# A change to a kernel

A Trainium2 kernel in Tile for eight cores. Each change is traced through the code before it is run; then its result is given, and at the end why.

## The inputs

From the reference program:

~~~python
D_MODEL = 1024
BATCH = 1
SEQ = 1024
DEPTH = 1
CHUNK = 64
LEFT_CHUNKS = 8
BAND = LEFT_CHUNKS + 1
N_MEM = 256
D_MIX = D_MODEL
ATT_HEADS = 8
ATT_HEAD_DIM = 64
D_ATT = ATT_HEADS * ATT_HEAD_DIM
CONV_GROUPS = 8
CONV_GROUP_DIM = 64
D_CONV = CONV_GROUPS * CONV_GROUP_DIM
CONV_W = 3
MAX_REL = 256
N_REL = 2 * MAX_REL + 1
D_IN_PROJ = 3 * D_ATT + 3 * D_CONV
X_HEADS = 4
X_HEAD_DIM = 128
D_X = X_HEADS * X_HEAD_DIM
N_EXPERTS = 32
TOP_K = 4
D_FF = D_MODEL
SWIGLU_LIMIT = 7.0
SWIGLU_ALPHA = 1.702
EXPERT_BLOCK = 128
EPS = 1e-6
NEG_INF = -1e30
kernel_name = "hybrid_chunk_attn_shortconv_memxattn_moe"
_drawn_inputs = setup_float32
def setup_float32(seed: int = 0) -> dict:
    key = jax.random.key(0)
    ks = jax.random.split(key, 26)
    f32 = jnp.float32
    def nrm(k, shape, scale):
        return jax.random.normal(k, shape, f32) * scale
    def gain(k, shape):
        return 1.0 + 0.1 * jax.random.normal(k, shape, f32)
    L = DEPTH
    return {
        "x": nrm(ks[0], (BATCH, SEQ, D_MODEL), 1.0),
        "mem": nrm(ks[1], (BATCH, N_MEM, D_MODEL), 1.0),
        "norm_mix_g": gain(ks[2], (L, D_MODEL)),
        "w_in": nrm(ks[3], (L, D_MODEL, D_IN_PROJ), D_MODEL ** -0.5),
        "q_norm_g": gain(ks[4], (L, ATT_HEAD_DIM)),
        "k_norm_g": gain(ks[5], (L, ATT_HEAD_DIM)),
        "rel_bias": nrm(ks[6], (L, ATT_HEADS, N_REL), 0.5),
        "conv_w": nrm(ks[7], (L, CONV_W, D_CONV), 0.5),
        "out_norm_a_g": gain(ks[8], (L, D_ATT)),
        "out_norm_b_g": gain(ks[9], (L, D_CONV)),
        "w_out": nrm(ks[10], (L, D_MIX, D_MODEL), D_MIX ** -0.5),
        "norm_xattn_g": gain(ks[11], (L, D_MODEL)),
        "norm_mem_g": gain(ks[12], (L, D_MODEL)),
        "w_xq": nrm(ks[13], (L, D_MODEL, D_X), D_MODEL ** -0.5),
        "w_xkv": nrm(ks[14], (L, D_MODEL, 2 * D_X), D_MODEL ** -0.5),
        "xq_norm_g": gain(ks[15], (L, X_HEAD_DIM)),
        "xk_norm_g": gain(ks[16], (L, X_HEAD_DIM)),
        "w_xo": nrm(ks[17], (L, D_X, D_MODEL), D_X ** -0.5),
        "norm_ffn_g": gain(ks[18], (L, D_MODEL)),
        "w_router": nrm(ks[19], (L, D_MODEL, N_EXPERTS), D_MODEL ** -0.5),
        "b_router": nrm(ks[20], (L, N_EXPERTS), 0.01),
        "w_gate_up": nrm(ks[21], (L, N_EXPERTS, D_MODEL, 2 * D_FF), D_MODEL ** -0.5),
        "b_gate_up": nrm(ks[22], (L, N_EXPERTS, 2 * D_FF), 0.02),
        "w_down": nrm(ks[23], (L, N_EXPERTS, D_FF, D_MODEL), D_FF ** -0.5),
        "b_down": nrm(ks[24], (L, N_EXPERTS, D_MODEL), 0.02),
    }
def setup_float32(seed=0):
    import zlib
    import numpy as np
    out = dict(_drawn_inputs(seed))
    spreads = {}
    factors = {'b_gate_up': 6.836, 'b_down': 7.877}
    for name, (base, spread) in spreads.items():
        noise = np.random.default_rng([zlib.crc32(name.encode()), seed]).standard_normal(out[name].shape)
        drawn = base * np.exp(spread * noise) if base else spread * noise
        out[name] = __import__('jax').numpy.asarray(drawn.astype(out[name].dtype))
    for name, factor in factors.items():
        out[name] = (out[name] * factor).astype(out[name].dtype)
    return out
def setup_inputs():
    return {k: jnp.asarray(v).astype(jnp.bfloat16) for k, v in setup_float32(0).items()}
~~~

## The kernel

This version passes the check below. Parts that the changes do not touch are left out, as marked.

~~~python
import concourse.bass as bass
from concourse import mybir
from concourse.libnrt import PhysicalAddress, logical_to_physical_core_id
from concourse.replica_groups import get_dma_mask_from_physical
BF = mybir.dt.bfloat16
F32 = mybir.dt.float32
H = mybir.dt.float16
I32 = mybir.dt.int32
U32 = mybir.dt.uint32
ALL = ("core_a", "core_b", "hbm")
A = mybir.AluOpType
AF = mybir.ActivationFunctionType
AX = mybir.AxisListType
GROUPS = [list(range(8))]
EPS = 1e-6
C = 256
NE = 4
def input_shard_spec():
    return {
        "x": (None, ALL, None),
        "rel_bias": (None, ALL, None),
        "conv_w": (None, None, ALL),
        "w_xkv": (None, None, ALL),
        "w_gate_up": (None, ALL, None, None),
        "b_gate_up": (None, ALL, None),
        "w_down": (None, ALL, None, None),
        "b_down": (None, ALL, None),
    }
def kernel(tc, ins, outs):
    nc = tc.nc
    V, S, PE, G = nc.vector, nc.scalar, nc.tensor, nc.gpsimd
# ... lines 32 to 35 left out
    top = stack.enter_context(tc.sbuf_pool(name="top", bufs=1))
    wpool = stack.enter_context(tc.sbuf_pool(name="wpool", bufs=1))
    dr = stack.enter_context(tc.tile_pool(name="dr", bufs=1, space=bass.MemoryType.DRAM))
    p1 = ExitStack()
    a = p1.enter_context(tc.sbuf_pool(name="a", bufs=1))
    b2 = p1.enter_context(tc.sbuf_pool(name="b2", bufs=2))
    ps = p1.enter_context(tc.psum_pool(name="ps", bufs=2))
    R2 = 10
    S.add_instruction(mybir.InstLoadActFuncSet(act_func_set_id=6, name=nc.get_next_instruction_name(), engine=mybir.EngineType.Activation))
    x_own = a.tile([128, 1024], BF, name="x_own")
    nc.sync.dma_start(out=x_own[:], in_=ins["x"][0])
    pid = nc.sync.partition_id()
    w_in_b = a.tile([128, 8, 384], BF, name="w_in_b", tag="w8")
    wi = ins["w_in"][0]
    for slot, g in enumerate((0, 1, 2, 4, 3, 5)):
        nc.sync.dma_start(out=w_in_b[:, :, slot * 64:(slot + 1) * 64],
                          in_=wi[:, bass.ds(pid * 64 + g * 512, 64)].rearrange("(p k) c -> p k c", p=128))
    gm_b = a.tile([128, 2, 8], BF, name="gm_b")
    for i, nm in enumerate(("norm_mix_g", "norm_mem_g")):
        nc.sync.dma_start(out=gm_b[:, i, :], in_=ins[nm][0].rearrange("(p k) -> p k", p=128))
    ones_f = top.tile([128, 128], F32, name="ones_f")
    V.memset(ones_f[:], 1.0)
    ident = top.tile([128, 128], BF, name="ident")
    ident_h = top.tile([128, 128], H, name="ident_h")
    G.affine_select(out=ident_h[:], in_=ones_f[:], pattern=[[-1, 128]], compare_op=A.is_equal, fill=0.0, base=0, channel_multiplier=1)
    G.tensor_copy(ident[:], ident_h[:])
    epst = top.tile([128, 1], F32, name="epst")
    V.memset(epst[:], EPS)
    def rstd(pool, src, scale, name, shape, eps=None, dt=F32, bufs=2):
        t = pool.tile(shape, F32, name=name + "_ln", tag="rs_ln" + str(shape), bufs=1)
        r = pool.tile(shape, dt, name=name + "_rs", tag="rs_rs" + str(shape) + str(dt), bufs=bufs)
        S.activation(t[:], src, AF.Ln, bias=(epst if eps is None else eps)[0:shape[0], :], scale=scale)
        S.activation(r[:], t[:], AF.Exp, scale=-0.5)
        return r
    def transpose_to(dst, src_t, evac, tag="tp"):
        tp = ps.tile([128, 8, 128], H, name="tp", tag="tp")
        for k in range(8):
            PE.transpose(tp[:, k, :], src_t[:, k::8], ident_h[:])
        evac(dst, tp)
    junk = a.tile([128, 1024], H, name="junk")
    hT2 = [a.tile([128, 8, 4, 128], H, name=f"hT{i}", tag=f"hTh{i}") for i in range(2)]
    hTo = b2.tile([128, 8, 128], H, name="hTo", tag="r2", bufs=R2)
    ss = a.tile([128, 2], F32, name="ss")
    S.activation(junk[:, 0:512], x_own[:, 0:512], AF.Square, accum_out=ss[:, 0:1])
    V.scalar_tensor_tensor(junk[:, 512:1024], x_own[:, 512:1024], 1.0, x_own[:, 512:1024], A.mult, A.mult, accum_out=ss[:, 1:2])
    ssum = a.tile([128, 1], F32, name="ssum")
    V.tensor_tensor(ssum[:], ss[:, 0:1], ss[:, 1:2], A.add)
    rx = rstd(b2, ssum[:], 1.0 / 1024, "rx", [128, 1])
    xn = b2.tile([128, 1024], H, name="xn", tag="r2", bufs=R2)
    V.tensor_scalar(xn[:], x_own[:], rx[:], None, A.mult)
    for i in range(2):
        tp = ps.tile([128, 8, 128], H, name="tp", tag="tp")
        for k in range(4):
            PE.transpose(tp[:, k, :], xn[:, 4 * i + k::8], ident_h[:])
        (V.tensor_copy if i == 0 else S.copy)(hTo[:, 4 * i:4 * i + 4, :], tp[:, 0:4, :])
    with tc.collective(replica_groups=GROUPS, shared_outs=[hT2[0][:], hT2[1][:]], sems=2) as cc:
        for i in range(2):
# ... lines 93 to 97 left out
    NOSYNC = mybir.DependencyInfo(mybir.DependencyClass.NoSync, mybir.DependencyReason.SCHED_ONLY)
    def later(i):
        tc.add_manual_dep(i.ins, trig.name, NOSYNC, reason="issue order")
    warm = ps.tile([128, 512], F32, name="warm", tag="mm")
    for _ in range(16):
        PE.matmul(warm[:], lhsT=ident_h[:], rhs=xn[:, 0:512], start=True, stop=True)
    anti = top.tile([128, 128], BF, name="anti")
    G.affine_select(out=anti[:], in_=ones_f[:], pattern=[[1, 128]], compare_op=A.is_equal, fill=0.0, base=-127, channel_multiplier=1)
    ustrict = top.tile([128, 128], BF, name="ustrict")
    G.affine_select(out=ustrict[:], in_=ones_f[:], pattern=[[1, 128]], compare_op=A.is_gt, fill=0.0, base=0, channel_multiplier=-1)
    ones_bf = top.tile([128, 128], BF, name="ones_bf")
    V.memset(ones_bf[:], 1.0)
    ones128 = top.tile([128, 128], BF, name="ones128")
    V.memset(ones128[:], 1.0 / 128)
    blk64 = top.tile([128, 128], BF, name="blk64")
# ... lines 113 to 115 left out
    blk512 = top.tile([128, 128], BF, name="blk512")
# ... lines 117 to 119 left out
    epsy = top.tile([128, 1], F32, name="epsy")
    V.memset(epsy[0:64, :], EPS)
    V.memset(epsy[64:128, :], EPS / 4096)
    iota_c = top.tile([128, C], F32, name="iota_c")
    G.iota(iota_c[:], [[1, C]], base=0, channel_multiplier=0, allow_small_or_imprecise_dtypes=True)
    iota_b = top.tile([128, C], BF, name="iota_b")
    G.tensor_copy(iota_b[:], iota_c[:])
    trash = top.tile([128, 2], F32, name="trash")
    G.iota(trash[:], [[128, 2]], base=1024, channel_multiplier=1, allow_small_or_imprecise_dtypes=True)
    info = top.tile([128, 8, NE, 5], BF, name="info")
    G.iota(info[:, :, :, 0], [[0, 8], [0, NE]], base=0, channel_multiplier=1, allow_small_or_imprecise_dtypes=True)
    G.iota(info[:, :, :, 1], [[128, 8], [0, NE]], base=0, channel_multiplier=0, allow_small_or_imprecise_dtypes=True)
    V.memset(info[:, :, :, 2], 1.0)
    scan01 = top.tile([128, NE, 8], F32, name="scan01")
    V.memset(scan01[:], 1.0)
    V.memset(scan01[:, :, 0:1], 0.0)
    def scale_rows(eng, dst, w, g, n):
        for k in range(n):
            eng.tensor_scalar(dst[:, k, :], w[:, k, :], g[:, k:k + 1], None, A.mult)
    ext = nc.dram_tensor("ext_bias", [768], BF)
    nc.sync.dma_start(out=ext[:][0:384].rearrange("(o n) -> o n", o=1), in_=ins["rel_bias"][0][:, 129:513])
    with nc.allow_non_contiguous_dma(reason="tiny"):
        nc.sync.dma_start(out=ext[:][384:768].rearrange("(o n u) -> o n u", o=1, u=1), in_=bass.AP(ins["rel_bias"], 512, [[1, 1], [0, 384], [1, 1]]))
    ms_t = []
    for i in range(2):
        t = b2.tile([128, 1024], BF, name=f"mem{i}", tag="r2", bufs=R2)
        later(G.memset(t[0:1, 0:1], 0.0))
        nc.sync.dma_start(out=t[:], in_=mem[i * 128:(i + 1) * 128, :])
        ms_t.append(t)
    w_xkv_b = b2.tile([128, 8, 128], BF, name="w_xkv_b", tag="r2", bufs=R2)
    later(G.memset(w_xkv_b[0:1, 0, 0:1], 0.0))
    nc.sync.dma_start(out=w_xkv_b[:], in_=ins["w_xkv"][0].rearrange("(p k) c -> p k c", p=128))
    par_b = a.tile([128, 24], BF, name="par_b")
    later(G.memset(par_b[:], 0.0))
    with nc.allow_non_contiguous_dma(reason="tiny"):
        nc.sync.dma_start(out=par_b[0:64, 16:17], in_=ins["q_norm_g"][0].rearrange("(p o) -> p o", o=1))
        nc.sync.dma_start(out=par_b[64:128, 16:17], in_=ins["k_norm_g"][0].rearrange("(p o) -> p o", o=1))
        nc.sync.dma_start(out=par_b[64:128, 19:22], in_=ins["conv_w"][0].rearrange("w c -> c w"))
        nc.sync.dma_start(out=par_b[:, 17:18], in_=ins["xq_norm_g"][0].rearrange("(p o) -> p o", o=1))
        nc.sync.dma_start(out=par_b[:, 18:19], in_=ins["xk_norm_g"][0].rearrange("(p o) -> p o", o=1))
        nc.sync.dma_start(out=par_b[0:64, 8:16], in_=ins["out_norm_a_g"][0].rearrange("(r p) -> p r", p=64))
        nc.sync.dma_start(out=par_b[64:128, 8:16], in_=ins["out_norm_b_g"][0].rearrange("(r p) -> p r", p=64))
    bias = a.tile([128, 5, 128], BF, name="bias")
    later(G.memset(bias[0:1, :, 0:1], 0.0))
    for j in range(5):
        nc.sync.dma_start(out=bias[:, j, :], in_=bass.AP(ext, 512 - 128 * j, [[1, 128], [1, 128]]))
    par = a.tile([128, 24], F32, name="par")
    g_x, g_o, gqk, gxf, cw = par[:, 0:8], par[:, 8:16], par[:, 16:17], par[:, 17:19], par[:, 19:22]
    bguf = top.tile([128, NE, 16], F32, name="bguf")
    def after(dst, src):
        G.tensor_copy(dst, src)
    w_xq_b = a.tile([128, 8, 512], BF, name="w_xq_b", tag="w8")
    wo = ins["w_out"][0].rearrange("(h r p) n -> h p r n", h=2, p=64)
    w_xo = a.tile([128, 4, 1024], BF, name="w_xo", tag="w8b")
    x3 = top.tile([128, 1024], F32, name="x3")
    h3 = top.tile([128, 1024], H, name="h3")
    bdn = top.tile([128, NE, 8], BF, name="bdn")
    NQ = 4
    CW = 1024 // NQ
    zbufs = [dr.tile([1280, CW], BF, name=f"zbuf{i}") for i in range(NQ)]
    hbuf = dr.tile([1024, 1024], H, name="hbuf")
    zero = a.tile([128, 512], BF, name="zero")
    later(G.memset(zero[:], 0.0))
    wgu_t, wdn_t = [None] * NE, [None] * NE
    def after_act(dst, src):
        S.copy(dst, src)
    def load_gu(e, pool, tag, gate=None, after=after, dyn=None, n=8):
        wg = wgu_t[e] if n < 0 else pool.tile([128, 8, 2048], BF, name=f"wgu{e}", tag=tag)
        ks = range(n) if n > 0 else range(8 + n, 8)
        if gate is not None:
            for k in ks:
                after(wg[0:1, k, 0:1], gate)
        if dyn is None:
            src = ins["w_gate_up"][0, e].rearrange("(p k) n -> p k n", p=128)
        else:
            src = ins["w_gate_up"][0, bass.ds(dyn, 1)].rearrange("o (p k) n -> p (o k) n", p=128)
        for k in ks:
            nc.sync.dma_start(out=wg[:, k, :], in_=src[:, k, :])
        wgu_t[e] = wg
        return wg
    def load_dn(e, pool, tag, gate=None, after=after, dyn=None, n=4):
        wd = wdn_t[e] if n < 0 else pool.tile([128, 8, 1024], BF, name=f"wdn{e}", tag=tag)
        ks = range(0, 2 * n, 2) if n > 0 else range(8 + 2 * n, 8, 2)
        if gate is not None:
            for k in ks:
                after(wd[0:1, k, 0:1], gate)
        if dyn is None:
            src = ins["w_down"][0, e].rearrange("(p k) n -> p k n", p=128)
        else:
            src = ins["w_down"][0, bass.ds(dyn, 1)].rearrange("o (p k) n -> p (o k) n", p=128)
        for k in ks:
            nc.sync.dma_start(out=wd[:, k:k + 2, :], in_=src[:, k:k + 2, :])
        wdn_t[e] = wd
        return wd
    gz = a.tile([128, 1], F32, name="gz")
    V.tensor_scalar(gz[:], hTo[:, 7, 0:1], 0.0, None, A.mult)
    gm = a.tile([128, 2, 8], F32, name="gm")
    V.tensor_scalar(gm[:].rearrange("p i k -> p (i k)"), gm_b[:].rearrange("p i k -> p (i k)"), gz[:], None, A.add)
    g_mix, g_mem = gm[:, 0, :], gm[:, 1, :]
    w_in = a.tile([128, 8, 384], H, name="w_in", tag="w6")
    w_xkv = a.tile([128, 8, 128], H, name="w_xkv")
    scale_rows(V, w_in, w_in_b, g_mix, 8)
    mss = a.tile([128, 2], F32, name="mss")
    later(G.memset(bguf[0:1, 0, 0:1], 0.0))
    later(G.memset(w_xq_b[0:1, 0, 0:1], 0.0))
    later(G.memset(w_xo[0:1, 0, 0:1], 0.0))
    nc.sync.dma_start(out=w_xq_b[:], in_=ins["w_xq"][0].rearrange("(p k) c -> p k c", p=128))
    nc.sync.dma_start(out=w_xo[:], in_=ins["w_xo"][0].rearrange("(h p) n -> p h n", p=128))
    g_ffn = a.tile([128, 1024], BF, name="g_ffn")
    later(G.memset(g_ffn[0:1, 0:1], 0.0))
    g_xb = a.tile([128, 1024], BF, name="g_xb")
    later(G.memset(g_xb[0:1, 0:1], 0.0))
    nc.sync.dma_start(out=g_xb[:], in_=bass.AP(ins["norm_xattn_g"], 0, [[0, 128], [1, 1024]]))
    nc.sync.dma_start(out=g_ffn[:], in_=bass.AP(ins["norm_ffn_g"], 0, [[0, 128], [1, 1024]]))
    w_r = a.tile([128, 8, 32], BF, name="w_r")
    later(G.memset(w_r[0:1, 0, 0:1], 0.0))
    nc.sync.dma_start(out=w_r[:], in_=ins["w_router"][0].rearrange("(p k) c -> p k c", p=128))
    b_r = a.tile([128, 32], BF, name="b_r")
    later(G.memset(b_r[0:1, 0:1], 0.0))
    nc.sync.dma_start(out=b_r[:], in_=bass.AP(ins["b_router"], 0, [[0, 128], [1, 32]]))
    G.dma_start(out=bguf[:], in_=ins["b_gate_up"][0].rearrange("e (p c) -> p e c", p=128))
    gk = a.tile([128, 1], F32, name="gk")
    V.tensor_scalar(gk[:], hT2[1][:, 0, 0, 0:1], 0.0, None, A.mult)
    V.tensor_scalar(par[:], par_b[:], gk[:], None, A.add)
    qn = b2.tile([128, 1024], H, name="qn", tag="r2", bufs=R2)
    kn = b2.tile([128, 1024], H, name="kn", tag="r2", bufs=R2)
    vcg = b2.tile([128, 1024], H, name="vcg", tag="r2", bufs=R2)
    bgs = b2.tile([128, 1024], H, name="bgs", tag="r2", bufs=R2)
    u = a.tile([128, 1026], H, name="u")
    cdiag = a.tile([128, 3, 128], H, name="cdiag")
    vtok = b2.tile([128, 8, 128], H, name="vtok", tag="r2", bufs=R2)
    yT = a.tile([128, 1024], H, name="yT")
    AB = [ps.tile([128, 2, 512], F32, name="AB", tag="big") for _ in range(2)]
    Cc = [ps.tile([128, 512], F32, name="Cc", tag="mm") for _ in range(2)]
    def proj(kh, hf, ms=(0, 1, 2)):
        for m in ms:
            dst = {0: AB[hf][:, 0, :], 1: AB[hf][:, 1, :], 2: Cc[hf][:]}[m]
            for k in range(4):
                PE.matmul(dst, lhsT=w_in[:, 4 * kh + k, m * 128:(m + 1) * 128], rhs=hT2[kh][:, 4 * hf:4 * hf + 4, k, :], start=kh == 0 and k == 0, stop=kh == 1 and k == 3, skip_group_check=True)
    HF = [slice(hf * 512, hf * 512 + 512) for hf in range(2)]
    hi = slice(64, 128)
    msqs, rs, hms, sps, pts, pTs, yps = {}, {}, [], {}, {}, {}, {}
    def square(hf):
        sq = b2.tile([128, 512], BF, name="sq", tag="sq")
        S.activation(sq[:], AB[hf][:, 0, :], AF.Square)
        msqs[hf] = sq
    def meansq(hf):
        msq = ps.tile([128, 512], F32, name="msq", tag="tp")
        PE.matmul(msq[:], lhsT=blk64[:], rhs=msqs[hf][:], start=True, stop=True)
        rs[hf] = rstd(b2, msq[:], 1.0, "rqk", [128, 512], bufs=1)
    def evac_b(hf):
        S.copy(bgs[hi, HF[hf]], Cc[hf][0:64, :])
    def evac_v(hf):
        V.tensor_copy(vcg[:, HF[hf]], AB[hf][:, 1, :])
    def evac_u(hf):
        V.scalar_tensor_tensor(u[hi, 2 + hf * 512:514 + hf * 512], Cc[hf][hi, :], 1.0 / 64, vcg[hi, HF[hf]], A.mult, A.mult)
    def evac_qk(hf):
        V.scalar_tensor_tensor(qn[0:64, HF[hf]], AB[hf][0:64, 0, :], gqk[0:64, :], rs[hf][0:64, :], A.mult, A.mult)
        V.scalar_tensor_tensor(kn[0:64, HF[hf]], AB[hf][hi, 0, :], gqk[hi, :], rs[hf][hi, :], A.mult, A.mult)
    def vtr(hf):
        tp = ps.tile([128, 8, 128], H, name="tpv", tag="tp")
        for i in range(4):
            tb = 4 * hf + i
            PE.transpose(tp[:, i, :], vcg[:, tb * 128:(tb + 1) * 128], ident_h[:])
        V.tensor_copy(vtok[:, 4 * hf:4 * hf + 4, 0:64], tp[:, 0:4, 0:64])
    def mem_sq(i):
        S.activation(junk[:], ms_t[i][:], AF.Square, bias=gz[:], accum_out=mss[:, i:i + 1])
    def mem_norm():
        mrs = rstd(b2, mss[:], 1.0 / 1024, "rm", [128, 2])
        for i in range(2):
            hm = b2.tile([128, 1024], H, name="hm", tag="r2", bufs=R2)
            V.tensor_scalar(hm[:], ms_t[i][:], mrs[:, i:i + 1], None, A.mult)
            hms.append(hm)
    def nkj(b):
        nk = min(b, 4) + 1
        return nk, 5 - nk
    def scores(b):
        nk, j0 = nkj(b)
        if b == 1:
            sp = (sps["t"], 512)
        else:
            t = ps.tile([128, 1024], F32, name="sp", tag="big")
            sps["t"] = t
            sp = (t, 0)
        t, o = sp
        sps[b] = sp
        q_b = qn[:, b * 128:(b + 1) * 128]
        at = lambda j, n=1: t[:, o + (j - j0) * 128:o + (j - j0 + n) * 128]
        for j in range(j0, 5):
            first = (j - j0) % 4 == 0
            PE.matmul(at(j), lhsT=bias[:, j, :], rhs=anti[:], start=first, stop=False, skip_group_check=True)
        kb = (b - nk + 1) * 128
        n1 = min(nk, 4)
        PE.matmul(at(j0, n1), lhsT=q_b, rhs=kn[:, kb:kb + n1 * 128], start=False, stop=True, skip_group_check=True)
        if nk == 5:
            PE.matmul(at(4), lhsT=q_b, rhs=kn[:, b * 128:(b + 1) * 128], start=False, stop=True, skip_group_check=True)
    def soft(b):
        nk, j0 = nkj(b)
        t, o = sps[b]
        src = t[:, o:o + nk * 128]
        negm = b2.tile([128, 1], F32, name="negm", tag="negm", bufs=3)
        V.tensor_reduce(negm[:], src, AX.X, A.max, negate=True)
        pt = b2.tile([128, 640], H, name="pt", tag="pt", bufs=3)
        S.activation(pt[:, 0:nk * 128], src, AF.Exp, bias=negm[:])
        pts[b] = pt
    def ptr(b):
        nk, j0 = nkj(b)
        tp = ps.tile([128, 1024], H, name="tpp", tag="tp")
        for j in range(nk):
            PE.transpose(tp[:, j * 128:(j + 1) * 128], pts[b][:, j * 128:(j + 1) * 128], ident_h[:])
        pT = b2.tile([128, 640], H, name="pT", tag="pT")
        V.tensor_copy(pT[:, 0:nk * 128], tp[:, 0:nk * 128])
        pTs[b] = pT
    def pv(b):
        nk, j0 = nkj(b)
        yp = ps.tile([128, 128], F32, name="yp", tag="mm")
        for j in range(nk):
            PE.matmul(yp[:], lhsT=vtok[:, b - nk + 1 + j, :], rhs=pTs[b][:, j * 128:(j + 1) * 128], start=j == 0, stop=j == nk - 1)
        yps[b] = yp
    def fin_l(b):
        ld = b2.tile([64, 128], F32, name="ld", tag="ld")
        S.activation(ld[:], yps[b][hi, :], AF.Ln)
        S.activation(ld[:], ld[:], AF.Exp, scale=-1.0)
        sps[b] = ld
    def fin(b):
        V.tensor_tensor(yT[0:64, b * 128:(b + 1) * 128], yps[b][0:64, :], sps[b][:], A.mult)
    def conv(hf):
        cvp = ps.tile([128, 512], F32, name="cvp", tag="mm")
        for w in range(3):
            PE.matmul(cvp[:], lhsT=cdiag[:, w, :], rhs=u[:, hf * 512 + w:hf * 512 + w + 512], start=w == 0, stop=w == 2)
        V.tensor_tensor(yT[hi, HF[hf]], cvp[hi, :], bgs[hi, HF[hf]], A.mult)
    hmT = [b2.tile([128, 8, 128], H, name=f"hmT{i}", tag="r2", bufs=R2) for i in range(2)]
    kvm = a.tile([128, 256], H, name="kvm")
    def mem_tr(i):
        transpose_to(hmT[i][:], hms[i], lambda d, t: S.copy(d, t[:]))
    def mem_kv(i):
        kvp = ps.tile([128, 128], F32, name="kvp", tag="mm")
        for k in range(8):
            PE.matmul(kvp[:], lhsT=w_xkv[:, k, :], rhs=hmT[i][:, k, :], start=k == 0, stop=k == 7)
        S.copy(kvm[:, i * 128:(i + 1) * 128], kvp[:])
    att = ExitStack()
    att.enter_context(tc.manual_schedule(engines={PE.engine, V.engine, S.engine}))
    V.tensor_scalar(gqk[0:64, :], gqk[0:64, :], 0.125, None, A.mult)
    V.memset(bias[0:64, 4, 0:64], -1e30)
    V.memset(bias[64:128, 0, 64:128], -1e30)
    V.memset(qn[64:128, :], 0.0)
    V.memset(kn[64:128, :], 0.0)
    V.memset(u[0:64, :], 0.0)
    V.memset(u[64:128, 0:2], 0.0)
    V.memset(vtok[:, :, 64:128], 1.0)
    proj(0, 0)
    proj(1, 0, (0,))
    mem_sq(0)
    square(0)
    proj(1, 0, (1,))
    evac_v(0)
    proj(1, 0, (2,))
    meansq(0)
    evac_b(0)
    evac_u(0)
    evac_qk(0)
    mem_sq(1)
    proj(0, 1)
    vtr(0)
    scores(0)
    scores(1)
    soft(0)
    soft(1)
    proj(1, 1, (0,))
    square(1)
    mem_norm()
    ptr(0)
    proj(1, 1, (1,))
    meansq(1)
    evac_v(1)
    proj(1, 1, (2,))
    evac_b(1)
    evac_qk(1)
    ptr(1)
    pv(0)
    vtr(1)
    scores(2)
    pv(1)
    evac_u(1)
    for w in range(3):
        G.tensor_scalar(cdiag[:, w, :], ident_h[:], cw[:, w:w + 1], None, A.mult)
    G.tensor_tensor(w_xkv[:], w_xkv_b[:], g_mem.unsqueeze(2).to_broadcast([128, 8, 128]), A.mult)
    w_out = []
    for n in range(2):
        t = a.tile([128, 8, 512], BF, name=f"w_out{n}", tag=f"hTh{n}")
        after(t[0:1, 0, 0:1], w_xq_b[0:1, 0, 0:1])
        after(t[64:65, 0, 0:1], w_xq_b[64:65, 0, 0:1])
        for q in range(2):
            nc.sync.dma_start(out=t[64 * q:64 * q + 64, :, :], in_=wo[q][:, :, n * 512:(n + 1) * 512])
        w_out.append(t)
    load_gu(0, wpool, "wguA", w_out[1][0:1, 0, 0:1])
    for b in range(2, 8):
        fin_l(b - 2)
        soft(b)
        if b > 2:
            ptr(b - 1)
        if b < 7:
            scores(b + 1)
        if b > 2:
            pv(b - 1)
        fin(b - 2)
        if b == 2 or b == 3:
            mem_tr(b - 2)
        if b == 3 or b == 4:
            mem_kv(b - 3)
            conv(b - 3)
        if b == 4:
            kva = a.tile([128, 8, 256], H, name="kva")
            with tc.collective(replica_groups=GROUPS, shared_outs=[kva[:]], sems=1) as cc:
                inc = cc.remote_dma_broadcast_einops(kva[:], kvm[:], remote_sem=cc.sems[0], repeat="R p f -> S p R f")
                cc.wait_inc(cc.sems[0], inc, acquire=[kva[:]])
    ptr(7)
    fin_l(6)
    fin(6)
    pv(7)
    fin_l(7)
    fin(7)
    att.close()
    gx = a.tile([128, 1], F32, name="gx")
    V.tensor_scalar(gx[:], gxf[:, 0:1], gxf[:, 1:2], 128.0 ** -0.5, A.mult, A.mult)
    knx = a.tile([128, 4, 256], H, name="knx")
    vx = a.tile([128, 8, 128], H, name="vx")
    def memory_keys():
        ksq = b2.tile([128, 4, 256], BF, name="ksq", tag="r2", bufs=R2)
        S.activation(ksq[:], kva[:, 0:4, :], AF.Square)
        for i in range(2):
            kms = ps.tile([128, 512], F32, name="kms", tag="mm")
            PE.matmul(kms[:], lhsT=ones128[:], rhs=ksq[:, 2 * i:2 * i + 2, :], start=True, stop=True)
            r = rstd(b2, kms[:], 1.0, "rk", [128, 512], bufs=1)
            V.tensor_tensor(knx[:, 2 * i:2 * i + 2, :].rearrange("p h m -> p (h m)"), kva[:, 2 * i:2 * i + 2, :].rearrange("p h m -> p (h m)"), r[:], A.mult)
        tp = ps.tile([128, 8, 128], H, name="tpx", tag="tp")
        for hh in range(4):
            for i in range(2):
                PE.transpose(tp[:, hh * 2 + i, :], kva[:, 4 + hh, i * 128:(i + 1) * 128], ident_h[:])
        V.tensor_copy(vx[:], tp[:])
        return ksq[:, 2:4, :]
    Y = a.tile([128, 8, 128], H, name="Y")
# ... lines 462 to 464 left out
    warm = ps.tile([128, 2, 512], F32, name="warm2", tag="big")
    def keep_warm(rhs, n):
        for _ in range(n):
            PE.matmul(warm[:, 0, :], lhsT=(ident if rhs.dtype == BF else ident_h)[:], rhs=rhs, start=True, stop=True)
    keep_warm(memory_keys(), 9)
    ysq = b2.tile([128, 8, 128], BF, name="ysq", tag="r2", bufs=R2)
    V.tensor_tensor(ysq[:, 0:4, :], Y[:, 0:4, :], Y[:, 0:4, :], A.mult)
    S.activation(ysq[:, 4:8, :], Y[:, 4:8, :], AF.Square)
    gateY = Y[0:1, 0, 0:1]
    load_gu(1, wpool, "wguB", gateY)
    load_dn(0, wpool, "wdnA", gateY)
    G.tensor_scalar(zero[0:1, 0:1], gateY, 0.0, None, A.mult)
    after(bdn[0:1, 0, 0:1], gateY)
    with nc.allow_non_contiguous_dma(reason="tiny"):
        nc.sync.dma_start(out=bdn[:], in_=ins["b_down"][0].rearrange("e (m p) -> p e m", p=128))
    for i in range(NQ):
        nc.sync.dma_start(out=zbufs[i][:].rearrange("(k p) n -> p k n", p=128), in_=zero[:, 0:CW].unsqueeze(1).to_broadcast([128, 10, CW]))
    yms = ps.tile([128, 128], F32, name="yms", tag="mm")
    for rr in range(8):
        PE.matmul(yms[:], lhsT=blk512[:], rhs=ysq[:, rr, :], start=rr == 0, stop=rr == 7)
    ry = rstd(b2, yms[:], 1.0, "ry", [128, 128], epsy, dt=F32)
    Yn = b2.tile([128, 8, 128], H, name="Yn", tag="r2", bufs=R2)
    mix = ps.tile([128, 2, 512], F32, name="mix", tag="big")
    for rr in range(8):
        V.scalar_tensor_tensor(Yn[:, rr, :], Y[:, rr, :], g_o[:, rr:rr + 1], ry[:], A.mult, A.mult)
    for n in range(2):
        PE.matmul(mix[:, n, :], lhsT=ident[:], rhs=x_own[:, n * 512:(n + 1) * 512], start=True, stop=False)
        for rr in range(8):
            PE.matmul(mix[:, n, :], lhsT=Yn[:, rr, :], rhs=w_out[n][:, rr, :], start=False, stop=rr == 7)
    keep_warm(Yn[:, 4:8, :], 12)
    x2 = b2.tile([128, 1024], F32, name="x2", tag="r4", bufs=1)
    xg32 = b2.tile([128, 1024], F32, name="xg32", tag="xg32", bufs=1)
    def norm_rows(res, nm, gain, dst, copy):
        s1 = b2.tile([128, 2], F32, name=nm + "s2", tag="nrs2")
        for n in range(2):
            h = slice(n * 512, (n + 1) * 512)
            S.activation(junk[:, h], res[:, n, :], AF.Square, accum_out=s1[:, n:n + 1])
            V.tensor_tensor(xg32[:, h], res[:, n, :], gain[:, h], A.mult)
        st = b2.tile([128, 1], F32, name=nm + "s", tag="nrs")
        V.tensor_scalar(st[:], s1[:, 0:1], 1.0 / 1024, EPS, A.mult, A.add)
        r = rstd(b2, s1[:, 1:2], 1.0 / 1024, nm, [128, 1], st)
        V.tensor_scalar(dst[:, 0:512], xg32[:, 0:512], r[:], None, A.mult)
        S.activation(dst[:, 512:1024], xg32[:, 512:1024], AF.Copy, scale=r[:])
        V.tensor_copy(copy[:].rearrange("p (n d) -> p n d", n=2), res[:])
    h2 = b2.tile([128, 1024], H, name="h2", tag="r2", bufs=R2)
    norm_rows(mix, "r2", g_xb, h2, x2)
    h2T = b2.tile([128, 8, 128], H, name="h2T", tag="r2", bufs=R2)
    def split_copy(d, t):
        V.tensor_copy(d[:, 0:4, :], t[:, 0:4, :])
        S.copy(d[:, 4:8, :], t[:, 4:8, :])
    transpose_to(h2T, h2, split_copy)
    xqp = ps.tile([128, 512], F32, name="xqp", tag="mm")
# ... lines 517 to 519 left out
    x2p = a.tile([128, 2, 1024], BF, name="x2p", tag="w6")
    G.tensor_copy(x2p[:, 0, :], x2[:])
    G.tensor_tensor(x2p[:, 1, :], x2[:], x2p[:, 0, :], A.subtract)
    qsq = a.tile([128, 4], F32, name="qsq")
    qx = a.tile([128, 4, 128], H, name="qx")
# ... lines 525 to 530 left out
    tp = ps.tile([128, 8, 128], H, name="tpq", tag="tp")
    for hh in range(4):
        PE.transpose(tp[:, hh, :], qx[:, hh, :], ident_h[:])
    qxT = a.tile([128, 4, 128], H, name="qxT")
    V.tensor_scalar(qxT[:], tp[:, 0:4, :], gx[:], None, A.mult)
    sx = ps.tile([128, 4, 256], F32, name="sx", tag="big")
    px = b2.tile([128, 4, 256], H, name="px", tag="r2", bufs=R2)
    mx = a.tile([128, 4], F32, name="mx")
    dx = a.tile([128, 4], F32, name="dx")
    rdx = a.tile([128, 4], F32, name="rdx")
    tp = ps.tile([128, 8, 128], H, name="tpm", tag="tp")
    pxT = b2.tile([128, 8, 128], H, name="pxT", tag="r2", bufs=R2)
    ox = ps.tile([128, 4, 128], F32, name="ox", tag="mm")
    oxT = a.tile([128, 4, 128], H, name="oxT")
    for hh in range(4):
        PE.matmul(sx[:, hh, :], lhsT=qxT[:, hh, :], rhs=knx[:, hh, :], start=True, stop=True)
    keep_warm(qxT[:], 7)
    for hh in range(4):
        V.tensor_reduce(mx[:, hh:hh + 1], sx[:, hh, :], AX.X, A.max, negate=True)
        V.tensor_tensor(mx[:, hh:hh + 1], mx[:, hh:hh + 1], rq[:, hh:hh + 1], A.mult)
        S.activation(px[:, hh, :], sx[:, hh, :], AF.Exp, bias=mx[:, hh:hh + 1], scale=rq[:, hh:hh + 1], accum_out=dx[:, hh:hh + 1])
    for hh in range(4):
        V.reciprocal(rdx[:, hh:hh + 1], dx[:, hh:hh + 1])
        V.tensor_scalar(px[:, hh, :], px[:, hh, :], rdx[:, hh:hh + 1], None, A.mult)
        for i in range(2):
            PE.transpose(tp[:, hh * 2 + i, :], px[:, hh, i * 128:(i + 1) * 128], ident_h[:])
        (V.tensor_copy if hh % 2 == 0 else S.copy)(pxT[:, 2 * hh:2 * hh + 2, :], tp[:, 2 * hh:2 * hh + 2, :])
    for hh in range(4):
        for i in range(2):
            PE.matmul(ox[:, hh, :], lhsT=vx[:, hh * 2 + i, :], rhs=pxT[:, hh * 2 + i, :], start=i == 0, stop=i == 1)
        (V.tensor_copy if hh % 2 == 1 else S.copy)(oxT[:, hh, :], ox[:, hh, :])
    xo = ps.tile([128, 2, 512], F32, name="xo", tag="big")
    for n in range(2):
        for i in range(2):
            PE.matmul(xo[:, n, :], lhsT=ident[:], rhs=x2p[:, i, n * 512:(n + 1) * 512], start=i == 0, stop=False)
        for hh in range(4):
            PE.matmul(xo[:, n, :], lhsT=oxT[:, hh, :], rhs=w_xo[:, hh, n * 512:(n + 1) * 512], start=False, stop=hh == 3)
    norm_rows(xo, "r3", g_ffn, h3, x3)
    gates = top.tile([128, 8, NE], F32, name="gates")
    gall = top.tile([128, 8, NE], F32, name="gall")
    with tc.collective(replica_groups=GROUPS, shared_outs=[hbuf[:], gall[:]], sems=2) as cc:
        inc = cc.remote_dma_broadcast_einops(hbuf[:], h3[:], remote_sem=cc.sems[0], repeat="R p f -> S (R p) f")
        cc.wait_inc(cc.sems[0], inc, acquire=[hbuf[:]])
        h3T = b2.tile([128, 8, 128], H, name="h3T", tag="r2", bufs=R2)
        transpose_to(h3T, h3, split_copy)
        lgp = ps.tile([128, 32], F32, name="lgp", tag="mm")
        for k in range(8):
            PE.matmul(lgp[:], lhsT=h3T[:, k, :], rhs=w_r[:, k, :], start=k == 0, stop=k == 7)
        lg = a.tile([128, 32], F32, name="lg")
        V.tensor_tensor(lg[:], lgp[:], b_r[:], A.add)
        t8 = a.tile([128, 8], F32, name="t8")
        V.max(t8[:], lg[:])
        nm8 = a.tile([128, 1], F32, name="nm8")
        V.tensor_scalar(nm8[:], t8[:, 0:1], -1.0, None, A.mult)
        ex = a.tile([128, 32], F32, name="ex")
        S.activation(ex[:], lg[:], AF.Exp, bias=nm8[:])
        gmr = a.tile([128, 32], F32, name="gmr")
        gs = a.tile([128, 1], F32, name="gs")
# ... lines 589 to 593 left out
    gsent = top.tile([128, 1], F32, name="gsent")
# ... lines 595 to 601 left out
    for i in range(2):
        for lst, nm in ((gT, "gt"), (sT, "st"), (lT, "lt")):
            t = m1.tile([128, C], BF, name=f"{nm}{i}")
            G.memset(t[:], 0.0)
            lst.append(t)
        t = m1.tile([128, 8, C], BF, name=f"yTe{i}")
# ... lines 608 to 610 left out
    NB = C // 128
# ... lines 612 to 614 left out
    bdnf = m1.tile([128, NE, 8], F32, name="bdnf")
    V.tensor_copy(bdnf[:], bdn[:])
    V.tensor_scalar(bguf[:, :, 1::2], bguf[:, :, 1::2], 1.0, None, A.add)
    msk = m1.tile([128, 8, NE], BF, name="msk")
    V.tensor_scalar(msk[:], gall[:], 0.0, None, A.is_gt)
    mflat = msk[:].rearrange("p r e -> p (r e)")
    rt = psr.tile([128, 512], F32, name="rt")
    totp = rt[:, 0:32].rearrange("p (r e) -> p r e", r=8)
    PE.matmul(totp.rearrange("p r e -> p (r e)"), lhsT=ones_bf[:], rhs=mflat, start=True, stop=True)
    intra = rt[:, 32:64].rearrange("p (r e) -> p r e", r=8)
    PE.matmul(intra.rearrange("p r e -> p (r e)"), lhsT=ustrict[:], rhs=mflat, start=True, stop=True)
    tot = m1.tile([128, NE, 8], F32, name="tot")
    V.tensor_copy(tot[:], totp.rearrange("p r e -> p e r"))
    incl = m1.tile([128, NE, 8], F32, name="incl")
    V.tensor_tensor_scan(incl[:].rearrange("p e r -> p (e r)"), scan01[:].rearrange("p e r -> p (e r)"), tot[:].rearrange("p e r -> p (e r)"), 0.0, A.mult, A.add)
    pcnt = m1.tile([1, 1], I32, name="pcnt")
    pmax = m1.tile([1, 1], F32, name="pmax")
    V.tensor_reduce(pmax[:], incl[0:1, :, 7], AX.X, A.max)
    V.tensor_scalar(pcnt[:], pmax[:], float(C - 1), None, A.add)
    V.tensor_scalar(pcnt[:], pcnt[:], C.bit_length() - 1, None, A.arith_shift_right)
    V.tensor_scalar(pcnt[:], pcnt[:], -1, 0, A.add, A.max)
    npass = nc.values_load(pcnt[0:1, 0:1], min_val=0, max_val=1024 // C - 1)
    base = m1.tile([128, NE, 8], F32, name="base")
    V.tensor_tensor(base[:], incl[:], tot[:], A.subtract)
    pos = base
    V.scalar_tensor_tensor(pos[:], intra.rearrange("p r e -> p e r"), 1.0, base[:], A.add, A.add)
    V.tensor_tensor(pos[:], pos[:], msk[:].rearrange("p r e -> p e r"), A.mult)
    V.tensor_scalar(pos[:], pos[:], -1.0, None, A.add)
    V.tensor_copy(info[:, :, :, 3], gall[:])
    ghi = m1.tile([128, 8, NE], F32, name="ghi")
    V.tensor_copy(ghi[:], info[:, :, :, 3])
    V.tensor_tensor(info[:, :, :, 4], gall[:], ghi[:], A.subtract)
    def slot_tables(e, pool, idp, sfx="", pos=pos):
        oh = ohp.tile([128, 8, C], BF, name="oh", tag="oh")
# ... lines 649 to 653 left out
        idf5 = pool.tile([128, NB, 5], F32, name="idf5", tag="idf5")
        V.tensor_copy(idf5[:].rearrange("p b c -> p (b c)"), idp)
        tok = pool.tile([128, NB], F32, name="tok", tag="tok")
        V.tensor_tensor(tok[:], idf5[:, :, 0], idf5[:, :, 1], A.add)
        idg = pool.tile([128, NB], U32, name="idg", tag=f"idg{e}{sfx}")
        V.tensor_copy(idg[:], tok[:])
        inv = pool.tile([128, NB], F32, name="inv", tag="inv")
        V.tensor_scalar(inv[:], idf5[:, :, 2], -1.0, -1.0, A.mult, A.subtract)
        V.tensor_tensor(inv[:], inv[:], trash[:, 0:NB], A.mult)
        V.tensor_tensor(inv[:], inv[:], tok[:], A.add)
        ids = pool.tile([128, NB], U32, name="ids", tag=f"ids{e}{sfx}")
        V.tensor_copy(ids[:], inv[:])
        gsl = pool.tile([128, NB], F32, name="gsl", tag=f"gsl{e}{sfx}")
# ... lines 667 to 669 left out
    def gather(idg, bk, pool, bufs=4, tag="xg"):
        xg = pool.tile([128, 1024], H, name="xg", tag=tag, bufs=bufs)
        gathered.append(G.indirect_dma_start(out=xg[:], out_offset=None, in_=hbuf[:], in_offset=bass.IndirectOffsetOnAxis(ap=idg[:, bk:bk + 1], axis=0)))
        return xg
    def behind_gather(dst, src):
        cp = G.tensor_copy(dst, src)
        tc.add_manual_dep(cp.ins, gathered[-1].ins.name, NOSYNC, reason="issue order")
    def load_x(xg_l, psm, behind=None):
        xgT = m2.tile([128, 8, C], BF, name="xgT", tag="xgT")
        for bk in range(NB):
            xg = xg_l[bk]
            tp = psm.tile([128, 8, 128], H, name="tpe", tag="tp")
            for k in range(8):
                t = PE.transpose(tp[:, k, :], xg[:, k::8], ident_h[:])
                if behind is not None and k == 0:
                    tc.add_manual_dep(t.ins, behind[0].ins.name, NOSYNC, reason="issue order")
            (V.tensor_copy if bk % 2 == 1 and behind is None else S.copy)(xgT[:, :, bk * 128:(bk + 1) * 128], tp[:])
        return xgT
    def gate_up(e, j, wg, xgT, actT, psm, dyn=True):
        gl = psm.tile([128, 2, C], F32, name="gl", tag="gl", bufs=3)
# ... lines 690 to 704 left out
    def down(e, m, wd, actT, yt, psm, dyn=True):
        yp = psm.tile([128, C], F32, name="ype", tag="ype")
        p = (lambda ap: ap.shape_from_register(rP[e])) if dyn else (lambda ap: ap)
        v = (lambda ap: ap.shape_from_register(rV[e])) if dyn else (lambda ap: ap)
        for j in range(8):
            lhsT = wd[:, j, m * 128:(m + 1) * 128] if dyn else wd[:, j, bass.ds(m * 128, 128)]
            PE.matmul(p(yp[:]), lhsT=lhsT, rhs=p(actT[:, j, :]), start=j == 0, stop=j == 7)
        y, bd = (yt[:, m, :], bdnf[:, e, m:m + 1]) if dyn else (yt[:, bass.ds(m, 1), :].rearrange("p m c -> p (m c)"), bdnf[:, e, bass.ds(m, 1)])
        V.tensor_scalar(v(y), v(yp[:]), 1.0 / 1.702, bd, A.mult, A.add)
    NM = 8 // NQ
    SYNC = mybir.DependencyInfo(mybir.DependencyClass.Sync, mybir.DependencyReason.DATA)
    writes = [[] for _ in range(NQ)]
    def rows():
        return m2.tile([128, 1024], BF, name="yr", tag="yr", bufs=3)
    def put(tab, yt, qs, psm, free=True, yrs=None):
        idg, ids, gsl = tab
        new = {q: [] for q in qs}
        for bk in range(NB):
            tp = psm.tile([128, 8, 128], BF, name="tpy", tag="tp")
# ... lines 724 to 728 left out
            for q in qs:
# ... lines 730 to 732 left out
                for p_ in writes[q]:
                    tc.add_manual_dep(w.ins, p_.name, SYNC, reason="adds of an earlier expert to these rows")
# ... lines 735 to 744 left out
    def load_regs(e, engs, src=None):
        cn = cnt[0:1, e:e + 1]
        if src is not None:
            cnl = m1.tile([1, 1], I32, name="cnl")
# ... lines 749 to 761 left out
    if True:
        if True:
# ... lines 764 to 766 left out
            with none.Else():
                posx = m1.tile([128, NE, 8], F32, name="posx")
                V.tensor_copy(posx[:], pos[:])
                rot = m1.tile([128, 16], F32, name="rot")
                def rotate(parts):
                    n = parts[0].shape[1:]
                    tv = rot[:, 0:n[0]]
                    V.tensor_copy(tv, parts[0])
                    for i in range(NE - 1):
                        V.tensor_copy(parts[i], parts[i + 1])
                    V.tensor_copy(parts[NE - 1], tv)
                with tc.For_i(0, npass):
                    V.tensor_scalar(posx[:], posx[:], float(-C), None, A.add)
                    with tc.For_i(0, NE) as ex_i:
# ... lines 781 to 784 left out
                        actT = m2.tile([128, 8, C], BF, name="actT", tag="actT")
# ... lines 786 to 800 left out
    wm = psm.tile([128, 512], F32, name="wm", tag="ype")
    def keep_busy(n, cols):
        for _ in range(n):
            PE.matmul(wm[:, 0:cols], lhsT=ident_h[:], rhs=h3[:, 0:cols], start=True, stop=True)
    c3 = m1.tile([1, 2], F32, name="c3")
    V.tensor_scalar(c3[:, 0:1], tabs[0][2][0:1, 0:1], 0.0, 3.0, A.mult, A.add)
    cnt = m1.tile([1, NE], I32, name="cnt")
# ... lines 808 to 820 left out
    for e in range(NE):
        actT = m2.tile([128, 8, C], BF, name="actT", tag="actT")
# ... lines 823 to 845 left out
    zr = wpool.tile([128, 2, NQ, 8, CW], BF, name="zr", tag="wguB")
    zin, rall = [zr[:, 0, q] for q in range(NQ)], [zr[:, 1, q] for q in range(NQ)]
    e = NE - 1
    res = m1.tile([128, 1024], BF, name="res")
    yrs = [rows() for _ in range(NB)]
    with tc.collective(replica_groups=GROUPS, shared_outs=[*zin, *rall], sems=2 * NQ + 2) as cc:
        for q in range(NQ):
# ... lines 853 to 858 left out
            for trig in list(nc.cur_bb.bb.instructions)[n0:]:
                for p_ in writes[q]:
                    tc.add_manual_dep(trig, p_.name, SYNC, reason="every block of the last expert")
            cc.wait_inc(cc.sems[q], inc, acquire=[zin[q]])
        for q in range(NQ):
            cols = slice(q * CW, (q + 1) * CW)
            fp = psm.tile([128, CW], F32, name="fp", tag="ype")
# ... lines 866 to 868 left out
        for arm in tc.SwitchCoreId([mybir.EngineType.Pool, mybir.EngineType.SP], n=128):
# ... lines 870 to 881 left out
            if rank != 0:
                cc.wait_inc(cc.sems[2 * NQ], NQ * masks[rank].bit_count(), acquire_for_writing=[res[:]], block_collective=True)
        cc.wait_inc(cc.sems[2 * NQ + 1], NQ * nc.gpsimd.remote_dma_broadcast_local_sem_inc, acquire_for_writing=[z_[:] for z_ in zbufs], block_collective=True)
    stack.close()
~~~

## The check

Each version is built for the chip and then run in the instruction-level simulator with its race detector on. The run must end, and the outputs must be finite and agree with the reference within bounds. A version can fail by a data race, a semaphore race, a deadlock, NaN or inf, wrong values, a read of memory that it has not written, or a refusal by the build. The simulator fills memory that was never written with NaN and refuses most reads of bytes that still belong to an earlier tile. Tile gives a tile its slot at its first write; tiles of one tag take their slots in the order in which the code first writes them, while other ready work may be reordered; a deadlock over slots is found when the kernel is built.

## Change 1, to the kernel above

~~~diff
--- before.py
+++ after.py
@@ -161,8 +161,7 @@
         nc.sync.dma_start(out=par_b[64:128, 8:16], in_=ins["out_norm_b_g"][0].rearrange("(r p) -> p r", p=64))
     bias = a.tile([128, 5, 128], BF, name="bias")
     later(G.memset(bias[0:1, :, 0:1], 0.0))
-    for j in range(5):
-        nc.sync.dma_start(out=bias[:, j, :], in_=bass.AP(ext, 512 - 128 * j, [[1, 128], [1, 128]]))
+    nc.sync.dma_start(out=bias[:], in_=bass.AP(ext, 0, [[1, 128], [128, 5], [1, 128]]))
     par = a.tile([128, 24], F32, name="par")
     g_x, g_o, gqk, gxf, cw = par[:, 0:8], par[:, 8:16], par[:, 16:17], par[:, 17:19], par[:, 19:22]
     bguf = top.tile([128, NE, 16], F32, name="bguf")
@@ -240,7 +239,6 @@
     G.dma_start(out=bguf[:], in_=ins["b_gate_up"][0].rearrange("e (p c) -> p e c", p=128))
     gk = a.tile([128, 1], F32, name="gk")
     V.tensor_scalar(gk[:], hT2[1][:, 0, 0, 0:1], 0.0, None, A.mult)
-    V.tensor_scalar(par[:], par_b[:], gk[:], None, A.add)
     qn = b2.tile([128, 1024], H, name="qn", tag="r2", bufs=R2)
     kn = b2.tile([128, 1024], H, name="kn", tag="r2", bufs=R2)
     vcg = b2.tile([128, 1024], H, name="vcg", tag="r2", bufs=R2)
@@ -251,7 +249,7 @@
     yT = a.tile([128, 1024], H, name="yT")
     AB = [ps.tile([128, 2, 512], F32, name="AB", tag="big") for _ in range(2)]
     Cc = [ps.tile([128, 512], F32, name="Cc", tag="mm") for _ in range(2)]
-    def proj(kh, hf, ms=(0, 1, 2)):
+    def proj(kh, hf, ms=(2, 0, 1)):
         for m in ms:
             dst = {0: AB[hf][:, 0, :], 1: AB[hf][:, 1, :], 2: Cc[hf][:]}[m]
             for k in range(4):
@@ -298,7 +296,7 @@
         if b == 1:
             sp = (sps["t"], 512)
         else:
-            t = ps.tile([128, 1024], F32, name="sp", tag="big")
+            t = ps.tile([128, 512], F32, name="sp2", tag="tp") if b == 2 else ps.tile([128, 1024], F32, name="sp", tag="big")
             sps["t"] = t
             sp = (t, 0)
         t, o = sp
@@ -307,7 +305,7 @@
         at = lambda j, n=1: t[:, o + (j - j0) * 128:o + (j - j0 + n) * 128]
         for j in range(j0, 5):
             first = (j - j0) % 4 == 0
-            PE.matmul(at(j), lhsT=bias[:, j, :], rhs=anti[:], start=first, stop=False, skip_group_check=True)
+            PE.matmul(at(j), lhsT=bias[:, 4 - j, :], rhs=anti[:], start=first, stop=False, skip_group_check=True)
         kb = (b - nk + 1) * 128
         n1 = min(nk, 4)
         PE.matmul(at(j0, n1), lhsT=q_b, rhs=kn[:, kb:kb + n1 * 128], start=False, stop=True, skip_group_check=True)
@@ -344,7 +342,7 @@
     def fin(b):
         V.tensor_tensor(yT[0:64, b * 128:(b + 1) * 128], yps[b][0:64, :], sps[b][:], A.mult)
     def conv(hf):
-        cvp = ps.tile([128, 512], F32, name="cvp", tag="mm")
+        cvp = ps.tile([128, 512], F32, name="cvp", tag="tp")
         for w in range(3):
             PE.matmul(cvp[:], lhsT=cdiag[:, w, :], rhs=u[:, hf * 512 + w:hf * 512 + w + 512], start=w == 0, stop=w == 2)
         V.tensor_tensor(yT[hi, HF[hf]], cvp[hi, :], bgs[hi, HF[hf]], A.mult)
@@ -359,48 +357,47 @@
         S.copy(kvm[:, i * 128:(i + 1) * 128], kvp[:])
     att = ExitStack()
     att.enter_context(tc.manual_schedule(engines={PE.engine, V.engine, S.engine}))
-    V.tensor_scalar(gqk[0:64, :], gqk[0:64, :], 0.125, None, A.mult)
-    V.memset(bias[0:64, 4, 0:64], -1e30)
-    V.memset(bias[64:128, 0, 64:128], -1e30)
     V.memset(qn[64:128, :], 0.0)
     V.memset(kn[64:128, :], 0.0)
     V.memset(u[0:64, :], 0.0)
     V.memset(u[64:128, 0:2], 0.0)
     V.memset(vtok[:, :, 64:128], 1.0)
     proj(0, 0)
-    proj(1, 0, (0,))
+    proj(1, 0)
     mem_sq(0)
+    evac_b(0)
     square(0)
-    proj(1, 0, (1,))
+    proj(0, 1, (2,))
+    meansq(0)
     evac_v(0)
-    proj(1, 0, (2,))
-    meansq(0)
-    evac_b(0)
+    V.tensor_scalar(par[:], par_b[:], gk[:], None, A.add)
+    V.tensor_scalar(gqk[0:64, :], gqk[0:64, :], 0.125, None, A.mult)
     evac_u(0)
+    mem_sq(1)
+    proj(0, 1, (0, 1))
     evac_qk(0)
-    mem_sq(1)
-    proj(0, 1)
+    V.memset(bias[0:64, 0, 0:64], -1e30)
+    V.memset(bias[64:128, 4, 64:128], -1e30)
     vtr(0)
     scores(0)
     scores(1)
     soft(0)
     soft(1)
-    proj(1, 1, (0,))
+    mem_norm()
+    proj(1, 1)
+    evac_b(1)
     square(1)
-    mem_norm()
     ptr(0)
-    proj(1, 1, (1,))
+    ptr(1)
     meansq(1)
+    pv(0)
+    scores(2)
     evac_v(1)
-    proj(1, 1, (2,))
-    evac_b(1)
+    soft(2)
     evac_qk(1)
-    ptr(1)
-    pv(0)
+    evac_u(1)
     vtr(1)
-    scores(2)
     pv(1)
-    evac_u(1)
     for w in range(3):
         G.tensor_scalar(cdiag[:, w, :], ident_h[:], cw[:, w:w + 1], None, A.mult)
     G.tensor_tensor(w_xkv[:], w_xkv_b[:], g_mem.unsqueeze(2).to_broadcast([128, 8, 128]), A.mult)
@@ -412,27 +409,28 @@
         for q in range(2):
             nc.sync.dma_start(out=t[64 * q:64 * q + 64, :, :], in_=wo[q][:, :, n * 512:(n + 1) * 512])
         w_out.append(t)
-    load_gu(0, wpool, "wguA", w_out[1][0:1, 0, 0:1])
-    for b in range(2, 8):
+    scores(3)
+    fin_l(0)
+    fin(0)
+    for b in range(3, 8):
         fin_l(b - 2)
         soft(b)
-        if b > 2:
-            ptr(b - 1)
+        ptr(b - 1)
+        fin(b - 2)
         if b < 7:
             scores(b + 1)
-        if b > 2:
-            pv(b - 1)
-        fin(b - 2)
-        if b == 2 or b == 3:
-            mem_tr(b - 2)
+        pv(b - 1)
         if b == 3 or b == 4:
-            mem_kv(b - 3)
             conv(b - 3)
-        if b == 4:
+            mem_tr(b - 3)
+        if b == 4 or b == 5:
+            mem_kv(b - 4)
+        if b == 5:
             kva = a.tile([128, 8, 256], H, name="kva")
             with tc.collective(replica_groups=GROUPS, shared_outs=[kva[:]], sems=1) as cc:
                 inc = cc.remote_dma_broadcast_einops(kva[:], kvm[:], remote_sem=cc.sems[0], repeat="R p f -> S p R f")
                 cc.wait_inc(cc.sems[0], inc, acquire=[kva[:]])
+            load_gu(0, wpool, "wguA", w_out[1][0:1, 0, 0:1])
     ptr(7)
     fin_l(6)
     fin(6)
~~~

### Trace

1. The hunks, in diff order.
 - Bias load: five DMAs from `ext` become one with source pattern `[[1, 128], [128, 5], [1, 128]]`, filling `bias` [128, 5, 128].
 - The `par` write on V leaves its old place and reappears inside the manual schedule.
 - `proj` default order becomes (2, 0, 1), so `Cc` is first written before `AB`.
 - `scores(2)` takes a [128, 512] F32 tile of tag "tp", not "big".
 - `scores` reads `bias[:, 4 - j, :]`.
 - `conv` moves from tag "mm" to "tp".
 - The prologue is reordered: the two bias memsets move and swap block index, and `soft(2)` and `scores(3)` come earlier.
 - The loop starts at b=3, `fin` precedes `pv`, and `mem_tr`, `mem_kv`, the `kva` collective and `load_gu(0)` move.

2. Is the bias content the same? Before, block j held `ext[512 - 128j + p + c]`. Now block i holds `ext[p + 128i + c]`, so block 4 - j holds `ext[p + 512 - 128j + c]`, which is equal. The largest index is 127 + 512 + 127 = 766, below 768. Elements 0..383 and 384..767 come from the two earlier `ext` writes, and this DMA spans both; the old j=2 read, 256..510, also crossed 384. The destination takes its partitions from dim 0 with a 640-element row, and no element is named twice. The masks move from 4 to 0 (`bias[0:64, 0, 0:64]`) and from 0 to 4, matching `4 - j`. They stand after the DMA and before `scores(0)` in program order. Index, mask and range agree.

3. Does anyone read `par` before its new write? Its views are `gqk`, `cw`, `g_o`, `gxf` and `g_x`. The first reads in the new order are `V.tensor_scalar(gqk[0:64, :], ...)`, directly after the write, and then `evac_qk(0)`. `evac_u(0)` reads only `Cc`, `vcg` and a constant. `cdiag` reads `cw` on G further down; `gx` and `g_o` follow `att.close()`. `par_b` is wholly memset before its DMAs, and `gk` is still computed earlier. The in-place scaling by 0.125 runs once. No reader is stranded.

4. PSUM size: "tp" is 1024 fp16 = 2 KiB, one bank, times 2. "mm" is one bank times 2, and "big" two banks times 2. That makes 8 banks. The new `sp2` is 512 × 4 = 2 KiB and `cvp` also 2 KiB, so the total stays 8.

5. Accumulation in `sp2`: b=2 gives nk=3, j0=2, using columns 0..383. `first` holds for j=2 only. The Trainium skill's PSUM page says that a `first_mm` matmul clears the written bits of the whole bank on the quadrants it writes; M=128 covers all four. Blocks j=3 and 4 therefore overwrite, and the q·k matmul over 384 columns adds. `scores(3)` has 512 columns with one start, and `scores(1)` sits at offset 512, the other bank of the b=0 tile. In `proj`, each of the three destinations has its own bank and is started only at kh=0, k=0, so splitting `proj(0, 1)` around `meansq(0)` disturbs no group.

6. Can "tp" slots deadlock, with PE, V and S in written order? The first writes run: msq0 (A), tpv0 (B), tpp0 (A), tpp1 (B), msq1 (A), sp2 (B), tpv1 (A), tpp2 (B), cvp0 (A), mem0 (B), tpp3 (A), cvp1 (B), mem1 (A), tpp4 (B).
 - tpp0 needs the Ln of `meansq(0)`; tpp1 needs the `vtr(0)` copy. Both are written earlier.
 - msq1 needs the `ptr(0)` copy, which on V stands behind `mem_norm`. That waits for S's Ln/Exp, which precede `evac_b(1)` on S.
 - sp2 needs the `ptr(1)` copy. tpv1 needs the Ln of `meansq(1)`, which precedes `soft(2)`'s Exp.
 - tpp2 needs both readers of sp2, and `soft(2)` is written before the loop.
 - cvp0 needs the `vtr(1)` copy, mem0 the `ptr(2)` copy, tpp3 the `conv(0)` multiply, cvp1 the S copy of mem0, mem1 the `ptr(3)` copy, and tpp4 the `conv(1)` multiply.
 Every wait points backward in the common order, so no cycle forms here.

7. "big": AB0, AB1, sp01, sp3, sp4, sp5, sp6. sp01 needs `square(0)`, `evac_v(0)` and `evac_qk(0)`, all before `scores(0)`. sp3 needs `soft(0)` and `soft(1)`; sp4 needs AB1's readers `square(1)`, `evac_v(1)` and `evac_qk(1)`, all before `scores(4)`; sp5 (b=4) needs `soft(3)` from b=3; sp6 (b=5) needs `soft(4)` from b=4. The last, sp7 at b=6, needs `soft(5)` from b=5.

8. "mm": warm, Cc0, Cc1, yp0, yp1, yp2, yp3, kvp0, yp4, kvp1, yp5, yp6, yp7. yp0 after Cc0 needs `evac_b(0)` and `evac_u(0)`. yp1 after Cc1 needs `evac_b(1)` and `evac_u(1)`, both before `pv(1)`. yp2 needs `fin_l(0)` and `fin(0)`, placed before the loop; yp3 needs `fin(1)` at b=3. kvp0 at b=4 needs `fin(2)`, now earlier in that trip. yp4 at b=5 needs kvp0's copy; kvp1 needs `fin(3)`, earlier in that trip; yp5 at b=6 needs kvp1's copy; yp6 needs `fin(4)`; yp7 needs `fin(5)`. This row is backward-pointing.

9. Data order for the earlier work. `scores(2)` and `scores(3)` read q and k tokens up to 383 and 511, inside what `evac_qk(0)` wrote. `scores(4)` at b=3 reaches token 639 and follows `evac_qk(1)`. `pv(1)` reads `vtok` 0..1, `pv(4)` reads 0..4; `vtr(1)` precedes the latter. `conv(0)` reads `u` columns 0..513: columns 0..1 come from the memset and 2..513 from `evac_u(0)`. `conv(1)` reads 512..1025, completed by `evac_u(1)`.

10. Small rings. `pt` has 3 slots: pt3 needs `ptr(0)`. `pT` has 2: pT2 needs `pv(0)`, pT3 needs `pv(1)`. `ld` has 2: ld2 needs `fin(0)`. `sps[b]` is replaced by `ld` only after `soft(b)` has used it, for b=0, 2 and 7 alike. The single-slot `rqk` result of hf=1 waits for `evac_qk(0)`, which is earlier. In "r2", xn, hTo, mem0, mem1, w_xkv_b, qn, kn, vtok, bgs and vcg make 10; hm0 and hm1 reuse xn and hTo, whose readers are done. hmT0 and hmT1 reuse the mem tiles, last read in `mem_norm`.

11. Does the collective send complete data? `kvm` halves are written by `mem_kv(0)` at b=4 and `mem_kv(1)` at b=5, and the broadcast stands after the latter in the b=5 trip. `hmT[0]` is made at b=3 and `hmT[1]` at b=4, each one trip before use. `w_xkv` is scaled on G before the loop. The first `kva` reader, `memory_keys`, comes after. The semaphore count and its wait are untouched.

12. `load_gu(0, ...)` now follows the collective. It keeps its gate `w_out[1][0:1, 0, 0:1]`, its tag "wguA" and its tile, and no printed reader of `wgu_t[0]` lies between the old and new places. The expert code that reads it is partly left out but stands far below.

13. Bank sharing: could S and V meet in `Cc[0]`? `evac_b(0)` reads partitions 0..63 and `evac_u(0)` reads 64..127. The skill's PSUM page says different quadrants of a bank may be accessed together. PE's neighbouring writes go to `Cc[1]` and `AB[1]`, other banks. `cvp` has a bank of its own while live. The evacuation shapes and operands are unchanged.

14. Weighing: no fault was met. The riskiest new access is `scores(2)` in a "tp" bank between msq1 and tpv1; its release hangs on `soft(2)`, written before `ptr(2)` takes that slot. The second is the reversed bias index, closed by the matching memsets. The forecast is that this version runs to the end with the same values.

Verdict before the run: it passes the check (chance of passing: 88 in 100).

### Result

The version passed the check.

## Why change 1 passed

A near version deadlocked:

~~~text
concourse.bass_interp.DeadlockException: Deadlock detected!
Tile kvp_552 (needed by I-553, InstMatmult from kernel.py::356) is waiting for a slot of tag 'mm' of pool 'ps' (bufs=2); all of that tag's slots are held by yp_489, yp_531.
Tile wgu3_1829 (needed by I-1830, InstDMACopy from kernel.py::196) is waiting for a slot of tag 'wguA' of pool 'wpool' (bufs=1); all of that tag's slots are held by wgu0_607.
If the tiles on a line above must be live at the same time, raise bufs= for their tag or give some of them another tag.
Core 0, ins I-554, InstMatmult from kernel.py::356 deadlocked waiting for instruction I-553, InstMatmult from kernel.py::356 to start in instruction I-554
[cut]
~~~

From that version to this one:

~~~diff
--- before.py
+++ after.py
@@ -411,12 +411,14 @@
         w_out.append(t)
     scores(3)
+    fin_l(0)
+    fin(0)
     for b in range(3, 8):
-        fin_l(b - 3)
+        fin_l(b - 2)
         soft(b)
         ptr(b - 1)
+        fin(b - 2)
         if b < 7:
             scores(b + 1)
         pv(b - 1)
-        fin(b - 3)
         if b == 3 or b == 4:
             conv(b - 3)
@@ -430,7 +432,5 @@
                 cc.wait_inc(cc.sems[0], inc, acquire=[kva[:]])
             load_gu(0, wpool, "wguA", w_out[1][0:1, 0, 0:1])
-    fin_l(5)
     ptr(7)
-    fin(5)
     fin_l(6)
     fin(6)
~~~

The near version broke at tag "mm" of `ps`, with two slots. Its order in the loop is yp2 (b=3), then yp3 and kvp0 (b=4). So kvp0's first write in `mem_kv(0)` needs yp2 freed by `fin_l(2)` and `fin(2)`. Here both run at b=4 as `fin_l(b - 2)` and `fin(b - 2)`, before `mem_kv(b - 4)`.

In the near version the index was `b - 3`, so `fin_l(2)` and `fin(2)` were written at b=5, after `mem_kv(0)`. Under `manual_schedule`, S's `S.copy(kvm...)` of kvp0 stands before `fin_l(2)`, and PE's `ptr(4)` stands behind kvp0's matmuls and V's `fin(2)` behind `ptr(4)`'s copy. The slot therefore waited for a reader that waited for it. The message agrees: `kvp_552` waits on 'mm' while `yp_489` and `yp_531` hold both slots, and in written order the two tiles of that tag before kvp0 are yp2 and yp3. The `wgu3` line is likely a later tile stuck behind the same stop.

The deciding rule is from the code and the message: on the ordered engines, a reader that frees a slot must not stand behind work that waits for the tile reusing that slot. Being written later is not by itself fatal: in the near version `fin(0)` was written after `pv(2)`, which reuses yp0's slot, yet nothing ahead of it on V waited for yp2, and the build got past that point. Tile finds this while building, so nothing reaches a chip in the near version.

The trace in hindsight. Step 8 decided it: "kvp0 at b=4 needs `fin(2)`, now earlier in that trip". For kvp0 the index `b - 2` is what counts, since `mem_kv` is written after `pv` in the trip. The near version fails at that slot. Step 14 gave first place to `scores(2)` in a "tp" bank, while the shown failure lies in "mm". Step 12 rested partly on left-out expert code that reads `wgu_t[0]`. The passing run settles the bias reversal in the simulator only; the "tp" slot doubts were settled when the kernel was built. Behaviour on a chip was not run.

To carry over. When a change shifts which loop trip evacuates a PSUM tile under `manual_schedule`, list that tag's first writes in order and check that each slot's last reader is written before the tile that reuses it, counting other users of the tag such as kvp.
